# A change to a kernel

A Trainium2 kernel in raw Bass. Each change is traced through the code before it is run; then its result is given, and at the end why.

## The inputs

From the reference program:

~~~python
D_MODEL = 1024
BATCH = 1
SEQ = 1024
DEPTH = 1
MEM_LEN = 256
LN_EPS = 1e-5
DN_ALPHA = (2.0 * DEPTH) ** 0.25
DN_BETA = (8.0 * DEPTH) ** -0.25
DIL_GROUPS = ((128, 1), (512, 4), (2048, 16))
N_DIL_GROUPS = 3
DIL_HEADS = 4
DIL_HEAD_DIM = 128
DIL_WIDTH = DIL_HEADS * DIL_HEAD_DIM
DIL_GROUP_COLS = N_DIL_GROUPS * DIL_HEADS * DIL_HEAD_DIM
DIL_QKV_COLS = 3 * DIL_GROUP_COLS
DIL_BLOCK = 128
REL_BUCKETS = 32
REL_MAX_DIST = 2048
HG_HEADS = 4
HG_DK = 128
HG_DV = 128
HG_WIDTH = HG_HEADS * HG_DV
HG_COLS = 4 * HG_WIDTH
HG_I_OFF = DIL_QKV_COLS + HG_WIDTH
HG_CHUNK = 64
MEM_HEADS = 4
MEM_HEAD_DIM = 128
MEM_WIDTH = MEM_HEADS * MEM_HEAD_DIM
N_BRANCHES = 3
GATE_COLS = N_BRANCHES * D_MODEL
IN_COLS = DIL_QKV_COLS + HG_COLS + MEM_WIDTH + GATE_COLS
IN_SPLITS = (DIL_QKV_COLS, DIL_QKV_COLS + HG_COLS, DIL_QKV_COLS + HG_COLS + MEM_WIDTH)
PEER_HEADS = 8
PEER_N_KEYS = 128
PEER_N_EXPERTS = PEER_N_KEYS * PEER_N_KEYS
PEER_DHALF = 128
PEER_DKEY = 2 * PEER_DHALF
def setup_inputs(seed: int = 0) -> dict:
    key = jax.random.key(seed)
    ks = jax.random.split(key, 18)
    f32 = jnp.float32
    def nrm(k, shape, scale):
        return jax.random.normal(k, shape, f32) * scale
    col_scale = np.ones((IN_COLS,), np.float32)
    col_scale[2 * DIL_GROUP_COLS:3 * DIL_GROUP_COLS] = DN_BETA
    col_scale[HG_I_OFF:HG_I_OFF + HG_WIDTH] = DN_BETA
    mem_scale = np.concatenate([np.ones((MEM_WIDTH,)), np.full((MEM_WIDTH,), DN_BETA)]).astype(np.float32)
    d_inv = D_MODEL ** -0.5
    return {
        'x': nrm(ks[0], (BATCH, SEQ, D_MODEL), 1.0),
        'mem': nrm(ks[1], (BATCH, MEM_LEN, D_MODEL), 1.0),
        'w_in': nrm(ks[2], (DEPTH, D_MODEL, IN_COLS), d_inv) * jnp.asarray(col_scale),
        'b_gate': nrm(ks[3], (DEPTH, GATE_COLS), 0.1),
        'w_mem_kv': nrm(ks[4], (DEPTH, D_MODEL, 2 * MEM_WIDTH), d_inv) * jnp.asarray(mem_scale),
        'rel_bias': nrm(ks[5], (REL_BUCKETS, N_DIL_GROUPS * DIL_HEADS), 0.3),
        'hgrn_lb': nrm(ks[6], (DEPTH + 1, HG_HEADS * HG_DK), 0.1),
        'hgrn_norm_w': 1.0 + nrm(ks[7], (DEPTH, HG_WIDTH), 0.05),
        'w_branch': nrm(ks[8], (DEPTH, N_BRANCHES, DIL_WIDTH, D_MODEL), DIL_WIDTH ** -0.5 * DN_BETA),
        'w_out': nrm(ks[9], (DEPTH, D_MODEL, D_MODEL), d_inv * DN_BETA),
        'ln1_g': 1.0 + nrm(ks[10], (DEPTH, D_MODEL), 0.05),
        'ln1_b': nrm(ks[11], (DEPTH, D_MODEL), 0.02),
        'w_peer_q': nrm(ks[12], (DEPTH, D_MODEL, PEER_HEADS * PEER_DKEY), d_inv),
        'peer_sub_keys': nrm(ks[13], (DEPTH, PEER_HEADS, 2, PEER_N_KEYS, PEER_DHALF), PEER_DHALF ** -0.5),
        'peer_u': nrm(ks[14], (DEPTH, PEER_N_EXPERTS, D_MODEL), d_inv),
        'peer_v': nrm(ks[15], (DEPTH, PEER_N_EXPERTS, D_MODEL), DN_BETA),
        'ln2_g': 1.0 + nrm(ks[16], (DEPTH, D_MODEL), 0.05),
        'ln2_b': nrm(ks[17], (DEPTH, D_MODEL), 0.02),
    }
def setup_inputs(seed=0):
    import zlib
    import numpy as np
    out = dict(_drawn_inputs(seed))
    spreads = {}
    factors = {'b_gate': 3.343, 'rel_bias': 3.58, 'hgrn_norm_w': 3.003, 'ln2_b': 2.881}
    for name, (base, spread) in spreads.items():
        noise = np.random.default_rng([zlib.crc32(name.encode()), seed]).standard_normal(out[name].shape)
        drawn = base * np.exp(spread * noise) if base else spread * noise
        out[name] = __import__('jax').numpy.asarray(drawn.astype(out[name].dtype))
    for name, factor in factors.items():
        out[name] = (out[name] * factor).astype(out[name].dtype)
    return out
~~~

## The kernel

This version passes the check below. Parts that the changes do not touch are left out, as marked.

~~~python
import math
from contextlib import ExitStack
import numpy as np
import concourse.bass as bass
from concourse import mybir
F32 = mybir.dt.float32
F32R = mybir.dt.float32r
U32 = mybir.dt.uint32
ALU = mybir.AluOpType
ACT = mybir.ActivationFunctionType
AX = mybir.AxisListType.X
P = 128
S = 1024
D = 1024
KD = D // P
HALF = 512
NHALF = S // HALF
NB = HALF // P
NH = 4
# ... lines 20 to 22 left out
CH = 64
NCH = HALF // CH
PH = 8
TOPK = 16
SLOTS = PH * TOPK
ALPHA = 2.0 ** 0.25
EPS = 1e-5
SCALE = 128.0 ** -0.5
# ... lines 31 to 33 left out
BUCKET_MAX_DIST = 2048
NBLK = NHALF * NB
U_ROWS = 8
# ... lines 37 to 46 stand in the diff
G_OUT = E_MID * (D // P) // E_ROWS
G_PQ = G_OUT + E_OUT * (D // P // 2) // E_ROWS
C_Q, C_K, C_V = 0, G * NH * P, 2 * G * NH * P
# ... lines 50 to 60 left out
NT = T_PQ + 2 * PH
LATER = NT // 2 - T_MID // 2
# ... lines 63 to 75 left out
def shape_constants():
    onehot, mask = bucket_constants()
    s, c = np.arange(P)[:, None], np.arange(P)[None, :]
    causal = ((s <= c) & (s // CH == c // CH)).astype(np.uint32)
    resets = (np.arange(HALF) % CH != 0).astype(np.float32)
    return {
        "c_ident": np.eye(P, dtype=np.float32),
        "c_onehot": onehot,
        "c_mask": mask,
        "c_causal": np.tile(causal, (1, NB)),
# ... lines 86 to 92 stand in the diff
        self.sem = sem
        self.seed = seed
        self.names = names
        self.n = len(names)
        self.at = {name: i + 1 for i, name in enumerate(names)}
        assert len(self.at) == self.n, "two steps of one name"
        self.emitted = 0
    def after(self, name, it):
        return (it + self.seed) * self.n + self.at[name]
    def mark(self, name):
        assert self.names[self.emitted % self.n] == name, (self.names[self.emitted % self.n], name)
# ... lines 104 to 110 left out
        self.before = {}
# ... lines 112 to 139 left out
def layer(nc, A):
# ... lines 141 to 159 left out
    h1_d = dram("h1_d", (NHALF * NB, P, D))
# ... lines 161 to 163 left out
    with ctx:
# ... lines 165 to 167 left out
        top = [base, base]
        where = {}
        def at(name, shape, dt=F32, offset=None):
            size = (int(np.prod(shape[1:])) * 4 + 31) // 32 * 32
            if offset is None:
                offset = top[0]
            top[0] = offset + size
            top[1] = max(top[1], top[0])
            assert name not in where
            where[name] = offset
            return nc.alloc_sbuf_tensor_at(name, list(shape), dt, offset=offset)
# ... lines 179 to 185 stand in the diff
        resets = at("resets", [P, HALF])
        cols = at("cols", [P, 36])
        lbc = at("lbc", [P, 32])
# ... lines 189 to 226 left out
        r_side = top[0]
# ... lines 228 to 233 left out
        coefe = at("coefe", [P, SLOTS])
# ... lines 235 to 239 left out
        assert top[0] <= r_side
        macc = at("macc", [P, 2, HALF], offset=r_br)
        r_ln = top[0]
        res = at("res", [P, NB, D], offset=r_head)
        qst = [at(f"qst{t}", [P, HALF]) for t in range(2)]
        r_top = top[0]
        ln_g = at("ln_g", [P, D], offset=r_ln)
        ln_b = at("ln_b", [P, D])
# ... lines 248 to 254 stand in the diff
            t.iota = at("iota" + tag, [P, TOPK])
# ... lines 256 to 267 stand in the diff
            t.idxu = at("idxu" + tag, [P, SLOTS], U32)
            t.gex = at("gex" + tag, [P, PH, TOPK])
# ... lines 270 to 277 stand in the diff
        rows36 = at("rows36", [36, P])
        tab = at("tab", [P, G * NH, 2 * P])
        relb = at("relb", [BUCKETS, G * NH])
        sk_n = at("sk_n", [P, 2 * PH, P])
        sk_t = at("sk_t", [P, 2 * PH, P])
        mem_n = at("mem_n", [P, 2, D])
        mem_t = at("mem_t", [P, KD, MEM])
# ... lines 285 to 292 stand in the diff
        res2 = at("res2", [P, D])
        g2 = at("g2", [P, D])
# ... lines 295 to 309 stand in the diff
        PJ = [0, 1, 6]
        banks = Banks(JOBS, [2, 3, 4, 5])
        const_in = sem("const_in")
# ... lines 313 to 325 left out
        waited = sem("waited")
        PE = Steps(sem("pe_head"), PE_HEAD)
        V = Steps(sem("dve_head"), DVE_HEAD)
        AC = Steps(sem("act_head"), ACT_HEAD)
# ... lines 330 to 334 left out
        MV = Steps(sem("mid_dve"), "g0 g1 a1 g2 a2 hi lo".split())
# ... lines 336 to 350 left out
        TK = Steps(sem("topk_dve"), [f"{n}{q}" for q in range(4) for n in
# ... lines 352 to 354 left out
        qp_out = [sem(f"qp_out{i}") for i in range(2)]
        o_split = sem("o_split")
        tk_in, tk_out = sem("tk_in"), sem("tk_out")
# ... lines 358 to 364 left out
        par_in = sem("par_in")
        pk_in = [sem(f"pk_in{i}") for i in range(2)]
        h1_in, h1_raised = sem("h1_in"), sem("h1_raised")
        res2_in = sem("res2_in")
        u_in = [sem(f"u_in{i}") for i in range(U_ROWS)]
        v_in = [sem(f"v_in{i}") for i in range(V_TILES)]
# ... lines 371 to 373 left out
        hot_one, hot_ready, hot_scaled = sem("hot_one"), sem("hot_ready"), sem("hot_scaled")
        turned, paired, build_out = sem("turned"), sem("paired"), sem("build_out")
        closed, summed = sem("closed"), sem("summed")
# ... lines 377 to 383 left out
            return t.rearrange("p (r j) -> p r j", r=dil)
        def apart(eng):
            eng.sem_inc(waited, 1)
# ... lines 387 to 400 stand in the diff
        def edge_value(g, hf, h):
            per = 32 if g == 0 else 16
# ... lines 403 to 407 left out
        def _(sp):
            for b in range(2):
                sp.sem_inc(w_saved[b], 32)
            sp.dma_start(ident[:, :], A["c_ident"]).then_inc(const_in, 16)
            sp.dma_start(keys[:, :], A["c_keys"]).then_inc(const_in, 16)
            sp.dma_start(onehot[:, :, :], A["c_onehot"]).then_inc(const_in, 16)
            sp.dma_start(maskr[:, :, :], A["c_mask"]).then_inc(const_in, 16)
            sp.dma_start(relb[:, :], A["rel_bias"]).then_inc(const_in, 16)
            sp.dma_start(rows36[0:24, :], A["b_gate"].rearrange("l (a p) -> (l a) p", p=P)).then_inc(const_in, 16)
            sp.dma_start(rows36[24:32, :], A["hgrn_lb"].rearrange("l (a p) -> (l a) p", p=P)).then_inc(const_in, 16)
            sp.dma_start(rows36[32:36, :], A["hgrn_norm_w"].rearrange("l (a p) -> (l a) p", p=P)).then_inc(const_in, 16)
            sp.dma_start(mean_m[:, :], A["c_mean"]).then_inc(const_in, 16)
            sp.dma_start(causal[:, :], A["c_causal"]).then_inc(const_in, 16)
            sp.dma_start(resets[:, :], A["c_resets"]).then_inc(const_in, 16)
            sp.dma_start(sk_n[:, :, :], A["peer_sub_keys"].rearrange("l h t n k -> n (l h t) k")).then_inc(setup_in, 16)
            sp.dma_start(mem_n[:, :, :], A["mem"].rearrange("b (m p) d -> p (b m) d", p=P)).then_inc(setup_in, 16)
# ... lines 424 to 433 left out
            with nc.allow_non_contiguous_dma(reason="rows of a diagonal-constant block"):
                for g in range(2):
                    for h in range(NH):
                        src = bass.AP(tensor=bias_skew.tensor, offset=(g * NH + h) * P * 384 + P - 1, ap=[[383, P], [1, 2 * P]])
                        sp.dma_start(tab[:, g * NH + h, :], src).then_inc(setup_dma, 16)
                        n += 1
                for h in range(NH):
                    for u in range(4):
                        src = bass.AP(tensor=bias_skew.tensor, offset=(2 * NH + h) * P * 384 + 31, ap=[[383, 32], [32, 2], [1, 32]])
# ... lines 443 to 480 left out
            def load_queries(hf, tb, q):
                it = NB * hf + tb
                sp.wait_ge(TP.sem, TP.after(f"s{(q - 2) % 4}", it - (q < 2)))
                apart(sp)
                sp.dma_start(tk_tiles[hf].qs[q % 2][:, :, :],
                             qp_d[hf, 4 * q:4 * q + 4, :, bass.ds(P * tb, P)].rearrange("a p t -> p a t")).then_inc(qs_in[q % 2], 16)
# ... lines 487 to 539 left out
            def second_half():
# ... lines 541 to 553 left out
                sp.wait_ge(tk_out, 32 * NB + 32)
# ... lines 555 to 562 left out
            for hf in range(NHALF):
# ... lines 564 to 568 left out
                sp.dma_start(h1_d[NB * hf:NB * hf + NB].rearrange("b p d -> p b d"), res[:, :, :]).then_inc(h1_out, 16)
# ... lines 570 to 574 left out
            def load_picks(n):
                sp.dma_start(pidx[n % 2][:, :], idx_d[n]).then_inc(pk_in[n % 2], 16)
# ... lines 577 to 610 stand in the diff
                        sp.wait_ge(FV.sem, FV.after("sb", p - 2))
                        sp.dma_start(out_d[0, P * (p - 2):P * (p - 1), :], res2[:, :]).then_inc(p_out, 16)
# ... lines 613 to 619 stand in the diff
        @block.gpsimd
        def _(pool):
# ... lines 622 to 629 left out
            def split_hi_lo(b, m):
# ... lines 631 to 634 left out
                pool.tensor_tensor(out=w_hi[b][:, :, :], in0=w_raw[b][:, :, :],
                                   in1=zero1[:, :].unsqueeze(2).to_broadcast([P, KD, P]), op=ALU.add).then_inc(w_split[b], 1)
# ... lines 637 to 651 left out
            for hf in range(NHALF):
                t0 = LATER * hf
# ... lines 654 to 677 left out
        def _(pe):
# ... lines 679 to 718 left out
            def tile(n, hi, lo, k_n, out, ready=False):
                b, m = n
                if ready:
                    pe.wait_ge(hi_in[b], 16 * (m - NT // 2) + 16)
                else:
                    pe.wait_ge(w_split[b], 2 * (m - hf * (T_MID // 2)) + 3)
                for k in range(k_n):
                    first = pe.matmul(out, w_hi[b][:, k, :], hi[:, k, :], start=(k == 0), stop=False)
                    if k == 0:
                        first.then_inc(w_used[1 - b], 1)
                    pe.matmul(out, w_hi[b][:, k, :], lo[:, k, :], start=False, stop=False)
                if ready:
                    pe.wait_ge(lo_in[b], 16 * (m - NT // 2) + 16)
                else:
                    pe.wait_ge(w_split[b], 2 * (m - hf * (T_MID // 2)) + 4)
                for k in range(k_n):
                    last = pe.matmul(out, w_lo[b][:, k, :], hi[:, k, :], start=False, stop=(k == k_n - 1))
                    if ready and k == 0:
                        last.then_inc(hi_used[b], 1)
                return last
# ... lines 739 to 747 left out
            def scores_of(hf, tb, q, bank, emptied):
                tk, it = tk_tiles[hf], NB * hf + tb
                pe.wait_ge(tk_in, 32 * hf + 32)
                pe.wait_ge(qs_in[q % 2], 32 * it + 16 * (q // 2) + 16)
                pe.wait_ge(TK.sem, TK.after(*emptied))
                for n in range(4):
                    last = pe.matmul(ps[bank][:, P * n:P * n + P], tk.qs[q % 2][:, n, :], tk.skt[:, 4 * q + n, :], start=True, stop=True)
                last.then_inc(*TP.mark(f"s{q}"))
            for hf in range(NHALF):
                t0 = hf * NT // 2
# ... lines 758 to 760 left out
                with pe.Fori(0, NH) as h:
# ... lines 762 to 847 left out
                    for j in range(2):
                        out = bank(f"u{j}")
                        for n in range(4):
                            c = 2 * n + j
                            r0 = CH * j
# ... lines 853 to 934 left out
                with pe.Fori(0, KD // 2) as e:
# ... lines 936 to 939 left out
                    for t in range(2):
                        pe.wait_ge(OA.sem, OA.after(f"c{t}", it))
                        pe.wait_ge(OV.sem, OV.after(f"r{t}", it - 1))
                        transposes(ps[2 + t], [mixt[:, t, P * b:P * b + P] for b in range(NB)]).then_inc(*OP.mark(f"T{t}"))
# ... lines 944 to 946 left out
                with pe.Fori(0, PH // 2) as e2:
                    for e, t in ((2 * e2 + u, t) for u in range(2) for t in range(2)):
                        it = PH * hf + e
                        pe.wait_ge(QA.sem, QA.after(f"c{t}", it - 1))
                        tile((t, t0 + T_PQ // 2 + e), x_hi, x_lo, KD, ps[t][:, :]).then_inc(*QP.mark(f"Q{t}"))
# ... lines 952 to 954 left out
            def turn(n):
                pe.wait_ge(key_ready, n + 1)
                pe.wait_ge(u_coef, n + 1)
                item = turn_item(n)
                if item >= 2:
                    pe.wait_ge(build_out, item - 1)
                transposes(build_bank(item), [key_f[:, 0, :], key_f[:, 1, :], coef[:, :]]).then_inc(turned, 1)
            def raise_h1(n):
                pe.wait_ge(h1_in, 16 * n)
                for c in range(2):
# ... lines 965 to 993 stand in the diff
                if i < NTILE - 1 or p < NBLK:
# ... lines 995 to 1018 stand in the diff
            for st in (MA, OA, LA, XA, QA, TA):
                act.sem_inc(st.sem, st.n)
            for g in range(G):
                act.sem_inc(spilled[g], 32)
            for t in range(2):
                act.sem_inc(qp_out[t], 16)
            act.wait_ge(setup_pe, 1)
            act.activation(cols[:, :], ps[0][:, 0:36], ACT.Copy).then_inc(setup_act, 1)
# ... lines 1027 to 1030 left out
            for q in range(4):
                act.wait_ge(setup_pe, 5 + q)
                act.activation(sk_t[:, 4 * q:4 * q + 4, :].rearrange("p a n -> p (a n)"), ps[4 + q % 2][:, :], ACT.Copy).then_inc(setup_act, 1)
            for q in range(4):
                act.wait_ge(setup_pe, 9 + q)
                act.activation(mem_t[:, 2 * q:2 * q + 2, :].rearrange("p a m -> p (a m)"), ps[6 + q % 2][:, :], ACT.Copy).then_inc(setup_act, 1)
            act.wait_ge(setup_pe, 13)
            for j in range(2):
                act.activation(km[:, 2 * j:2 * j + 2, :].rearrange("p a m -> p (a m)"), ps[j][:, :], ACT.Copy).then_inc(setup_act, 1)
            act.wait_ge(setup_pe, 14)
            for m in range(2):
                act.activation(vm[:, m, :], ps[2 + m][:, :], ACT.Copy).then_inc(setup_act, 1)
# ... lines 1043 to 1053 left out
            def gate_exps(hf, tb):
                act.wait_ge(TK.sem, TK.after("gsub3", NB * hf + tb))
                act.activation(tk_tiles[hf].gex[:, :, :], tk_tiles[hf].gex[:, :, :], ACT.Exp).then_inc(*TA.mark("ex"))
            def store_topk(hf, tb):
                it = NB * hf + tb
                act.wait_ge(TK.sem, TK.after("gate", it))
                apart(act)
                act.dma_start(idx_d[bass.ds(it, 1)].rearrange("a p k -> (a p) k"), tk_tiles[hf].idxu[:, :]).then_inc(tk_out, 16)
                act.dma_start(gate_d[bass.ds(it, 1)].rearrange("a p k -> (a p) k"), tk_tiles[hf].gout[:, :]).then_inc(tk_out, 16)
# ... lines 1063 to 1065 left out
            for hf in range(NHALF):
                t0 = hf * NT // 2
                split_hi(2 * hf)
                cross(act, boundary(hf, 0))
                with act.Fori(0, NH) as h:
# ... lines 1071 to 1086 left out
                    def exps(g, i, source, tag):
                        for b in range(NB):
                            act.activation(prob[i][:, b, :], source(b), ACT.Exp, bias=stat[:, g, 0, b:b + 1],
                                           scale=(SCALE if tag == "m" else 1.0), accum_out=stat[:, g, 1, b:b + 1]).then_inc(*AC.mark(f"x{tag}_{b}"))
# ... lines 1091 to 1233 left out
                def query(e, t):
                    it = PH * hf + e
                    act.wait_ge(QP.sem, QP.after(f"Q{t}", it))
                    act.wait_ge(qp_out[t], 16 * it + 16)
                    act.activation(qst[t][:, :], ps[t][:, :], ACT.Copy).then_inc(*QA.mark(f"c{t}"))
                    act.wait_ge(QA.sem, QA.after(f"c{t}", it))
                    apart(act)
                    act.dma_start(qp_d[hf, bass.ds(2 * e + t, 1)].rearrange("a p k -> (a p) k"), qst[t][:, :]).then_inc(qp_out[t], 16)
# ... lines 1242 to 1244 left out
                with act.Fori(1, PH) as e:
                    weight_hi(0, t0 + T_PQ // 2 + e)
                    query(e - 1, 1)
                    weight_hi(1, t0 + T_PQ // 2 + e)
                    query(e, 0)
                query(PH - 1, 1)
                if hf == 1:
                    e_gelus()
                cross(act, boundary(hf, 4))
                if hf == 0:
# ... lines 1255 to 1273 stand in the diff
            def root(n):
# ... lines 1275 to 1301 stand in the diff
            dve.sem_inc(V.sem, V.n)
            for st in (MV, OV, LV, XV, TK):
                dve.sem_inc(st.sem, st.n)
            dve.sem_inc(u_dots, U_ROWS)
            dve.sem_inc(tk_out, 32)
# ... lines 1307 to 1310 left out
            for g in range(G):
                last = dve.tensor_tensor(out=brow[:, g, :], in0=ps[1 + g][0:NH, 0:384], in1=maskr[:, g, :], op=ALU.add)
# ... lines 1313 to 1355 left out
            def topk(hf, tb, q, part, bank):
# ... lines 1357 to 1438 left out
            def topk_gates(hf, tb):
                tk, it = tk_tiles[hf], NB * hf + tb
                dve.wait_ge(TA.sem, TA.after("ex", it))
                dve.tensor_reduce(out=tk.gsm[:, 0, :], in_=tk.gex[:, :, :], axis=AX, op=ALU.add).then_inc(*TK.mark("gsum"))
                dve.wait_ge(TK.sem, TK.after("gsum", it))
                dve.reciprocal(tk.gsm[:, 1, :], tk.gsm[:, 0, :]).then_inc(*TK.mark("grec"))
                dve.wait_ge(TK.sem, TK.after("grec", it))
                dve.tensor_tensor(out=tk.gout[:, :].rearrange("p (h k) -> p h k", h=PH), in0=tk.gex[:, :, :],
                                  in1=tk.gsm[:, 1, :].unsqueeze(2).to_broadcast([P, PH, TOPK]), op=ALU.mult).then_inc(*TK.mark("gate"))
# ... lines 1448 to 1462 left out
            for hf in range(NHALF):
# ... lines 1464 to 1638 left out
                for b in range(3):
                    part = slice(NH * b, NH * b + NH)
# ... lines 1641 to 1684 left out
                for tb in range(NB):
                    dve.wait_ge(LV.sem, LV.after(f"st{tb}", hf))
                    apart(dve)
                    dve.bn_aggr(out=bmv[:, tb, 0:2], in_=bst[:, tb, :, :]).then_inc(*LV.mark(f"ag{tb}"))
# ... lines 1689 to 1692 left out
                for tb in range(NB):
                    dve.wait_ge(LV.sem, LV.after("rc", hf))
                    dve.tensor_scalar(out=res[:, tb, :], in0=res[:, tb, :], scalar1=bmv[:, tb, 0:1], scalar2=bmv[:, tb, 3:4],
                                      op0=ALU.subtract, op1=ALU.mult).then_inc(*LV.mark(f"nm{tb}"))
                for tb in range(NB):
                    dve.wait_ge(LV.sem, LV.after(f"nm{tb}", hf))
                    dve.tensor_tensor(out=res[:, tb, :], in0=res[:, tb, :], in1=ln_g[:, :], op=ALU.mult).then_inc(*LV.mark(f"sg{tb}"))
                for tb in range(NB):
                    dve.wait_ge(LV.sem, LV.after(f"sg{tb}", hf))
                    dve.tensor_tensor(out=res[:, tb, :], in0=res[:, tb, :], in1=ln_b[:, :], op=ALU.add).then_inc(*LV.mark(f"sb{tb}"))
                split_lo(2 * hf + 1)
                cross(dve, boundary(hf, 3))
                if hf == 1:
                    with dve.Fori(0, PH // 2) as e:
# ... lines 1707 to 1710 left out
                    cross(dve, boundary(hf, 5))
            def split_keys(n):
# ... lines 1713 to 1735 stand in the diff
                dve.wait_ge(u_in[k % U_ROWS], 16 * (dots_before(n, k) // U_ROWS) + 16)
                dve.tensor_tensor_reduce(out=u_ring[:, k % U_ROWS, :], in0=u_ring[:, k % U_ROWS, :], in1=h1_up[:, :, :].rearrange("p c n -> p (c n)"),
                                         scale=1.0, scalar=0.0, op0=ALU.mult, op1=ALU.add, accum_out=coef[:, k:k + 1]).then_inc(u_dots, 1)
            def coefficients(n):
                dve.wait_ge(u_gelu, n)
                dve.tensor_tensor(out=coef[:, :], in0=coef[:, :], in1=pgate[n % 2][:, :], op=ALU.mult).then_inc(u_coef, 1)
            def add_rows(n):
                dve.wait_ge(closed, n + 1)
                dve.wait_ge(res2_in, 16 * n + 16)
                for c in range(2):
                    r = res2[:, HALF * c:HALF * c + HALF]
                    last = dve.scalar_tensor_tensor(out=r, in0=r, scalar=ALPHA, in1=ps[2 * (n % 2) + c][:, :], op0=ALU.mult, op1=ALU.add)
                last.then_inc(summed, 1)
            def finish(n, part):
                if part == 0:
                    dve.wait_ge(summed, n + 1)
                    for c in range(2):
                        last = dve.bn_stats(out=bst2[:, c, :], in_=res2[:, HALF * c:HALF * c + HALF])
                    last.then_inc(*FV.mark("st"))
                elif part == 1:
                    dve.wait_ge(FV.sem, FV.after("st", n))
                    dve.bn_aggr(out=bmv2[:, 0:2], in_=bst2[:, :, :]).then_inc(*FV.mark("ag"))
                    dve.wait_ge(FV.sem, FV.after("ag", n))
                    dve.tensor_scalar(out=bmv2[:, 2:3], in0=bmv2[:, 1:2], scalar1=EPS, scalar2=None, op0=ALU.add).then_inc(*FV.mark("ep"))
                elif part == 2:
                    dve.wait_ge(FA.sem, FA.after("sq", n))
                    dve.reciprocal(bmv2[:, 3:4], bmv2[:, 3:4]).then_inc(*FV.mark("rc"))
                    dve.wait_ge(FV.sem, FV.after("rc", n))
                    dve.tensor_scalar(out=res2[:, :], in0=res2[:, :], scalar1=bmv2[:, 0:1], scalar2=bmv2[:, 3:4],
                                      op0=ALU.subtract, op1=ALU.mult).then_inc(*FV.mark("nm"))
                elif part == 3:
                    dve.wait_ge(par_in, 32)
                    dve.wait_ge(FV.sem, FV.after("nm", n))
                    dve.tensor_tensor(out=res2[:, :], in0=res2[:, :], in1=g2[:, :], op=ALU.mult).then_inc(*FV.mark("sg"))
                else:
# ... lines 1771 to 1799 stand in the diff
    import concourse.bacc as bacc
    from concourse.bass_utils import run_bass_kernel_spmd
    nc = bacc.Bacc("TRN2", target_bir_lowering=False, num_devices=1)
    arrays = {f"in_{n}": np.ascontiguousarray(inputs[n]) for n in _INS}
    arrays |= {f"in_{n}": a for n, a in shape_constants().items()}
    aps = {n[3:]: nc.dram_tensor(n, a.shape, mybir.dt.from_np(a.dtype), kind="ExternalInput").ap() for n, a in arrays.items()}
    aps["out"] = nc.dram_tensor("out_0", (1, S, D), F32, kind="ExternalOutput").ap()
# ... lines 1807 to 1809 left out
~~~

## The check

Each version is built for the chip and then run in the instruction-level simulator with its race detector on. The run must end, and the outputs must be finite and agree with the reference within bounds. A version can fail by a data race, a semaphore race, a deadlock, NaN or inf, wrong values, a read of memory that it has not written, or a refusal by the build. The simulator fills memory that was never written with NaN and refuses most reads of bytes that still belong to an earlier tile. The race detector takes semaphore waits and drains, with what follows from them, as order. Queue order serves between TensorE's matmuls and transposes, except in the row-tile case below; on another engine it does not order a compute instruction's write after an earlier compute instruction's read, whatever the distance. It also counts as data races, when nothing orders them, two engines on one PSUM bank and 32-partition quadrant, reads included; two matmuls from different row tiles of one tiling mode into one bank and quadrant; and two Pool instructions in which different Q7 cores both read or both write the same 16 partitions, the cores being counted from each operand's start partition. A wait on an engine's compute instruction covers its earlier compute instructions. Most reads of SBUF or PSUM bytes last written under another tensor's name are refused, padding included.

## Change 1, to the kernel above

~~~diff
--- before.py
+++ after.py
@@ -37,10 +37,12 @@
 V_TILES = 4
 TOK = 4
 NTILE = P // 2
-NSUB = 2 * P // TOK
-NPAIR = NSUB // 2
-T_SUB = NSUB - 3
-DOT_SUBS = NSUB - 6
+NSUB = P // TOK
+HALF_T = NTILE // 2
+ROWS = 2 * P
+DOT_TILES = HALF_T - 4
+TURN_TILE = HALF_T - 2
+PICK_TILE = HALF_T // 2
 E_ROWS = 4
 E_GROUPS = SLOTS // E_ROWS
 E_MID, E_OUT, E_PQ = 8, 8, 8
@@ -86,7 +88,7 @@
         "c_resets": np.tile(resets, (P, 1)),
         "c_mean": np.full((P, P), 1.0 / P, np.float32),
         "c_iota": np.tile(np.arange(TOPK, dtype=np.float32), (P, 1)),
-        "c_keys": np.tile(np.arange(P, dtype=np.float32), (P, 1)),
+        "c_keys": np.tile(np.arange(P + NTILE, dtype=np.float32) % P, (P, 1)),
     }
 class Steps:
     def __init__(self, sem, names, seed=1):
@@ -179,7 +181,7 @@
         def over(name, other, shape):
             return nc.alloc_sbuf_tensor_at(name, list(shape), F32, offset=where[other])
         ident = at("ident", [P, P])
-        keys = at("keys", [P, P])
+        keys = at("keys", [P, P + NTILE])
         r_c = top[0]
         mean_m = at("mean_m", [P, P])
         causal = at("causal", [P, HALF], U32)
@@ -248,7 +250,7 @@
         mixt = at("mixt", [P, 2, HALF])
         bst = at("bst", [P, NB, 2, 6])
         bmv = at("bmv", [P, NB, 4])
-        def topk_tiles(tag, offset):
+        def topk_tiles(tag, offset, rest=None):
             t = Tiles()
             t.skt = at("skt" + tag, [P, 2 * PH, P], offset=offset)
             t.qs = [at(f"qs{i}{tag}", [P, 4, P]) for i in range(2)]
@@ -256,12 +258,16 @@
             t.vals = at("vals" + tag, [P, 4, TOPK])
             t.inds = at("inds" + tag, [P, 4, TOPK], U32)
             t.indf = at("indf" + tag, [P, 4, TOPK])
-            t.left = at("left" + tag, [P, 4, P])
+            follow = top[0]
+            t.left = at("left" + tag, [P, 4, P], offset=rest)
             t.cand = at("cand" + tag, [P, 2, TOPK, TOPK])
             t.cleft = at("cleft" + tag, [P, 2, TOPK * TOPK])
             t.pick = over("pick" + tag, "cand" + tag, [P, 4 * TOPK, TOPK])
             t.best = at("best" + tag, [P, PH, TOPK])
             t.pos = at("pos" + tag, [P, PH, TOPK], U32)
+            if rest is not None:
+                assert top[0] <= rest + 2 * D * 4
+                top[0] = follow
             t.posu = at("posu" + tag, [P, 2, 2, TOPK], U32)
             t.posf = at("posf" + tag, [P, 2, 2, TOPK])
             t.got = at("got" + tag, [P, 2, 2, TOPK])
@@ -270,8 +276,7 @@
             t.gsm = at("gsm" + tag, [P, 2, PH])
             t.gout = at("gout" + tag, [P, SLOTS])
             return t
-        r_c1 = r_c + P * P * 4
-        tk_tiles = [topk_tiles("_side", r_side), topk_tiles("_own", r_c1)]
+        tk_tiles = [topk_tiles("_side", r_side)]
         onehot = at("onehot", [BUCKETS, G, 384], offset=r_head)
         maskr = at("maskr", [NH, G, 384])
         brow = at("brow", [NH, G, 384])
@@ -285,8 +290,7 @@
         wkv = at("wkv", [P, KD, HALF])
         wvv = over("wvv", "x_hi", [P, KD, HALF])
         x_n = [at("x_n0", [P, NB, D], offset=r_side), at("x_n1", [P, NB, D], offset=r_top)]
-        table = [at(f"table{i}", [P, P, P], offset=r_c + P * P * 4 * i) for i in range(2)]
-        assert where["gout_own"] + 4 * SLOTS <= top[0]
+        table = at("table", [P, ROWS, P], offset=r_c)
         u_ring = at("u_ring", [P, U_ROWS, D])
         v_ring = at("v_ring", [P, V_TILES, D])
         h1 = at("h1", [P, D])
@@ -295,15 +299,17 @@
         b2 = at("b2", [P, D])
         pidx = [at(f"pidx{i}", [P, SLOTS], U32) for i in range(2)]
         pgate = [at(f"pgate{i}", [P, SLOTS]) for i in range(2)]
-        by_slot = [at(f"by_slot{i}", [P, 3, P]) for i in range(2)]
-        hot1 = [at(f"hot1_{i}", [P, TOK, NTILE]) for i in range(2)]
+        by_slot = at("by_slot", [P, 3, P])
+        hot1 = [at(f"hot1_{i}", [P, TOK, P]) for i in range(2)]
         hot2 = [at(f"hot2_{i}", [P, TOK, P]) for i in range(2)]
         bst2 = at("bst2", [P, 2, 6])
         bmv2 = at("bmv2", [P, 4])
         assert top[0] <= where["coefe"]
-        key_u = at("key_u", [P, 2, SLOTS], U32, offset=where["coefe"] + 4 * SLOTS)
-        key_f = at("key_f", [P, 2, SLOTS])
+        key_u = at("key_u", [P, 2, SLOTS], U32, offset=where["hot2_0"])
+        key_f = at("key_f", [P, 2, SLOTS], offset=where["hot2_1"])
         coef = coefe
+        tk_tiles.append(topk_tiles("_own", where["table"] + 3 * HALF_T * P * 4, where["g2"]))
+        assert top[0] <= where["table"] + 4 * HALF_T * P * 4
         ps = [ctx.enter_context(nc.psum_tensor(f"ps{i}", [P, HALF], F32)) for i in range(6)]
         h1_up = ctx.enter_context(nc.psum_tensor("h1_up", [P, 2, HALF], F32))
         ps += [h1_up[:, c, :] for c in range(2)]
@@ -387,14 +393,32 @@
         def dots_before(n, k):
             return SLOTS * (n - 1) + k
         def turn_item(n):
-            return (NPAIR + 1) * n - (n > 0)
-        def pair_item(n, b):
-            last = b == NPAIR - 1 and n + 1 < NBLK
-            return (NPAIR + 1) * n + 1 + b + last
+            return (NSUB + 1) * n
+        def pair_item(n, sub):
+            return (NSUB + 1) * n + 1 + sub
         def build_bank(item):
             return ps[4 + item % 2]
-        def dots_by(sub):
-            return min(SLOTS, -(-SLOTS * (sub + 1) // DOT_SUBS))
+        def first_row(n):
+            return HALF_T * ((7 + 5 * n) % 8)
+        def row_of(n, i1):
+            return (first_row(n) + (i1 + NTILE * (n % 2)) % P) % ROWS
+        def tile_key(p, i):
+            late = i // HALF_T
+            return i % HALF_T + HALF_T * (((0, 3), (2, 1))[p % 2][late])
+        def dots_by(n, at_tile):
+            if n == 1:
+                done = -(-SLOTS * 3 // 4 * (at_tile + 1) // DOT_TILES) + SLOTS // 4
+            elif at_tile < 0:
+                done = 2 * (at_tile + HALF_T + 1)
+            else:
+                done = NTILE + -(-(SLOTS - NTILE) * (at_tile + 1) // DOT_TILES)
+            return min(SLOTS, done)
+        TOPK_TILE = HALF_T // 2
+        def topk_at(tile):
+            c = tile - TOPK_TILE
+            return (c // 16, c // 4 % 4, c % 4) if 0 <= c < 16 * NB else None
+        def score_bank(tb, q):
+            return (2 if TOPK_TILE + 16 * tb + 4 * q < NTILE else 4) + q % 2
         def cross(eng, n):
             eng.drain().then_inc(stage, 1)
             eng.wait_ge(stage, 3 * n)
@@ -577,34 +601,35 @@
                 sp.dma_start(pgate[n % 2][:, :], gate_d[n]).then_inc(pk_in[n % 2], 16)
             def load_h1(n):
                 sp.dma_start(h1[:, :], h1_d[n]).then_inc(h1_in, 16)
-            def load_values(j):
-                first = P * (NTILE * (j // NTILE % 2) + j % NTILE)
+            def load_values(p, i):
+                j = NTILE * p + i
+                first = P * tile_key(p, i)
                 sp.wait_ge(v_used, j + 1)
                 sp.dma_start(v_ring[:, j % V_TILES, :], v_tab[first:first + P, :]).then_inc(v_in[j % V_TILES], 16)
             load_picks(0)
             load_picks(1)
             load_h1(1)
             load_topk(1)
+            load_queries(1, 0, 0)
+            load_queries(1, 0, 1)
             for p in range(NBLK + 1):
                 for i in range(NTILE):
+                    part = topk_at(NTILE * p + i + 3)
+                    if part and part[2] == 0 and part[:2] > (0, 1):
+                        load_queries(1, *part[:2])
                     if p == 0 and i == 4:
-                        for c in range(10):
-                            load_queries(1, c // 4, c % 4)
-                            if c == 3:
-                                sp.wait_ge(h1_raised, 1)
-                                load_h1(2)
-                                load_picks(2)
-                                sp.dma_start(res2[:, :], h1_d[0]).then_inc(res2_in, 16)
-                                sp.dma_start(g2[:, :], A["ln2_g"].to_broadcast([P, D])).then_inc(par_in, 16)
-                                sp.dma_start(b2[:, :], A["ln2_b"].to_broadcast([P, D])).then_inc(par_in, 16)
-                    if p == 0 and i in range(4, 28, 4):
-                        c = 9 + i // 4
-                        load_queries(1, c // 4, c % 4)
-                    if i == 40 and p + 3 < NBLK:
+                        sp.wait_ge(turned, 1)
+                        load_picks(2)
+                        sp.wait_ge(h1_raised, 1)
+                        load_h1(2)
+                        sp.dma_start(res2[:, :], h1_d[0]).then_inc(res2_in, 16)
+                    if i == PICK_TILE + HALF_T and p + 3 < NBLK:
                         sp.wait_ge(h1_raised, p + 2)
                         load_h1(p + 3)
                         if p == 1:
                             sp.wait_ge(tk_out, 32 * NB * 2 + 32)
+                            sp.dma_start(g2[:, :], A["ln2_g"].to_broadcast([P, D])).then_inc(par_in, 16)
+                            sp.dma_start(b2[:, :], A["ln2_b"].to_broadcast([P, D])).then_inc(par_in, 16)
                         sp.wait_ge(turned, p + 2)
                         load_picks(p + 3)
                     if i == 24 and p >= 2:
@@ -613,7 +638,7 @@
                     if i == 44 and p >= 2:
                         sp.wait_ge(p_out, 16 * (p - 1))
                         sp.dma_start(res2[:, :], h1_d[p - 1]).then_inc(res2_in, 16)
-                    load_values(NTILE * p + i)
+                    load_values(p, i)
             sp.wait_ge(FV.sem, FV.after("sb", NBLK - 1))
             sp.dma_start(out_d[0, P * (NBLK - 1):P * NBLK, :], res2[:, :]).then_inc(p_out, 16)
             sp.wait_ge(p_out, 16 * NBLK)
@@ -965,29 +990,27 @@
                     last = pe.matmul(h1_up[:, c, :], ident[:, :], h1[:, HALF * c:HALF * c + HALF], start=True, stop=True)
                 last.then_inc(h1_raised, 1)
             def pair(n, sub):
-                g = NSUB * n + sub
-                item = pair_item(n, sub // 2)
-                pe.wait_ge(hot_ready, g + 1)
-                pe.wait_ge(hot_scaled, g + 1)
-                if sub % 2 == 0 and item >= 2:
+                item = pair_item(n, sub)
+                pe.wait_ge(hot_ready, NSUB * n + sub + 1)
+                pe.wait_ge(hot_scaled, NSUB * n + sub + 1)
+                if item >= 2:
                     pe.wait_ge(build_out, item - 1)
                 for m in range(TOK):
-                    c = NTILE * (TOK * (sub % 2) + m)
-                    last = pe.matmul(build_bank(item)[:, c:c + NTILE], hot2[g % 2][:, m, :], hot1[g % 2][:, m, :], start=True, stop=True)
+                    last = pe.matmul(build_bank(item)[:, P * m:P * m + P], hot2[sub % 2][:, m, :], hot1[sub % 2][:, m, :], start=True, stop=True)
                 last.then_inc(paired, 1)
             def values_of(p, i):
                 j = NTILE * p + i
-                i1 = NTILE * (p % 2) + i
-                if i == 0 and p < NBLK:
-                    pe.wait_ge(build_out, pair_item(p, NPAIR // 2 - 1) + 1)
-                    if p >= 2:
-                        pe.wait_ge(summed, p - 1)
-                if i == 0 and p >= 1:
-                    pe.wait_ge(build_out, pair_item(p - 1, NPAIR - 1) + 1)
+                i1 = tile_key(p, i)
                 pe.wait_ge(v_in[j % V_TILES], 16 * (j // V_TILES) + 16)
                 for n in range(max(p - 1, 0), min(p, NBLK - 1) + 1):
+                    if n == p and i == 0:
+                        pe.wait_ge(build_out, pair_item(p, NSUB - 1) + 1)
+                        if p >= 2:
+                            pe.wait_ge(summed, p - 1)
+                        elif p == 1:
+                            pe.wait_ge(TK.sem, TK.after("rest3", NB + 2))
                     for c in range(2):
-                        last = pe.matmul(ps[2 * (n % 2) + c][:, :], table[n % 2][:, i1, :], v_ring[:, j % V_TILES, HALF * c:HALF * c + HALF],
+                        last = pe.matmul(ps[2 * (n % 2) + c][:, :], table[:, row_of(n, i1), :], v_ring[:, j % V_TILES, HALF * c:HALF * c + HALF],
                                          start=(n == p and i == 0), stop=(n == p - 1 and i == NTILE - 1))
                         if n == p - 1 and i == NTILE - 1 and c == 1:
                             last.then_inc(closed, 1)
@@ -995,24 +1018,25 @@
                     last.then_inc(v_used, 1)
             turn(0)
             raise_h1(1)
-            for n in range(NBLK):
-                for sub in range(NSUB):
-                    if n == 0 and sub % 4 == 0:
-                        tb, q = sub // 16, sub // 4 % 4
-                        scores_of(1, tb, q, 2 + q % 2, (f"rest{(q - 2) % 4}", NB + tb - (q < 2)))
-                    pair(n, sub)
-                    if sub >= NSUB // 2:
-                        values_of(n, sub - NSUB // 2)
-                    elif n:
-                        values_of(n - 1, sub + NSUB // 2)
-                    if sub == T_SUB and n + 1 < NBLK:
-                        turn(n + 1)
-                        if n + 2 < NBLK:
-                            raise_h1(n + 2)
-            for i in range(NTILE // 2, NTILE):
-                values_of(NBLK - 1, i)
-            for i in range(NTILE):
-                values_of(NBLK, i)
+            for sub in range(NSUB):
+                pair(0, sub)
+            for p in range(NBLK + 1):
+                for i in range(NTILE):
+                    part = topk_at(NTILE * p + i)
+                    if part and part[2] == 0:
+                        tb, q = part[:2]
+                        if p == 1:
+                            pe.wait_ge(build_out, pair_item(1, NSUB - 1) + 1)
+                        scores_of(1, tb, q, score_bank(tb, q), (f"rest{(q - 2) % 4}", NB + tb - (q < 2)))
+                    if i == TURN_TILE and p + 1 < NBLK:
+                        if p == 1:
+                            pe.wait_ge(TK.sem, TK.after("rest3", 2 * NB - 1))
+                        turn(p + 1)
+                        if p + 2 < NBLK:
+                            raise_h1(p + 2)
+                    if i >= HALF_T and p + 1 < NBLK:
+                        pair(p + 1, i - HALF_T)
+                    values_of(p, i)
         @block.scalar
         def _(act):
             act.sem_inc(AC.sem, AC.n)
@@ -1255,19 +1279,29 @@
                     cross(act, boundary(hf, 5))
             def turn_out(n):
                 act.wait_ge(turned, n + 1)
-                act.activation(by_slot[n % 2][:, :, :].rearrange("p a t -> p (a t)"), build_bank(turn_item(n))[:, 0:3 * P], ACT.Copy).then_inc(build_out, 1)
+                if n:
+                    act.wait_ge(hot_ready, NSUB * n)
+                act.activation(by_slot[:, :, :].rearrange("p a t -> p (a t)"), build_bank(turn_item(n))[:, 0:3 * P], ACT.Copy).then_inc(build_out, 1)
             def scale(n, sub):
-                g = NSUB * n + sub
-                t0 = TOK * (sub % NPAIR)
-                act.wait_ge(hot_one, g + 1)
+                t0 = TOK * sub
+                act.wait_ge(hot_one, NSUB * n + sub + 1)
                 for m in range(TOK):
-                    last = act.activation(hot1[g % 2][:, m, :], hot1[g % 2][:, m, :], ACT.Copy, scale=by_slot[n % 2][:, 2, t0 + m:t0 + m + 1])
+                    last = act.activation(hot1[sub % 2][:, m, :], hot1[sub % 2][:, m, :], ACT.Copy, scale=by_slot[:, 2, t0 + m:t0 + m + 1])
                 last.then_inc(hot_scaled, 1)
-            def pair_out(n, b):
-                half, t0 = (n + 2 * b // NPAIR) % 2, 2 * TOK * (b % (NPAIR // 2))
-                act.wait_ge(paired, NSUB * n + 2 * b + 2)
-                act.activation(table[n % 2][:, NTILE * half:NTILE * half + NTILE, t0:t0 + 2 * TOK].rearrange("p i t -> p t i"),
-                               build_bank(pair_item(n, b))[:, :].rearrange("p (t i) -> p t i", i=NTILE), ACT.Copy).then_inc(build_out, 1)
+            def pair_out(n, sub):
+                t0, r0 = TOK * sub, first_row(n)
+                near = min(P, ROWS - r0)
+                src = build_bank(pair_item(n, sub))[:, :].rearrange("p (t i) -> p t i", i=P)
+                act.wait_ge(paired, NSUB * n + sub + 1)
+                if n == 0 and sub == 0:
+                    for t in range(2):
+                        act.wait_ge(qp_out[t], 16 * PH * NHALF + 16)
+                if n == 2 and sub == 0:
+                    act.wait_ge(tk_out, 32 * NBLK + 32)
+                last = act.activation(table[:, r0:r0 + near, t0:t0 + TOK].rearrange("p i t -> p t i"), src[:, :, 0:near], ACT.Copy)
+                if near < P:
+                    last = act.activation(table[:, 0:P - near, t0:t0 + TOK].rearrange("p i t -> p t i"), src[:, :, near:P], ACT.Copy)
+                last.then_inc(build_out, 1)
             def gelus(n):
                 act.wait_ge(u_dots, dots_before(n + 1, 0) + U_ROWS)
                 act.activation(coef[:, :], coef[:, :], ACT.Gelu).then_inc(u_gelu, 1)
@@ -1275,27 +1309,29 @@
                 act.wait_ge(FV.sem, FV.after("ep", n))
                 act.activation(bmv2[:, 3:4], bmv2[:, 2:3], ACT.Sqrt).then_inc(*FA.mark("sq"))
             turn_out(0)
-            for n in range(NBLK):
-                for sub in range(NSUB):
-                    scale(n, sub)
-                    if sub % 2 == 0 and n + sub:
-                        if sub:
-                            pair_out(n, sub // 2 - 1)
-                        else:
-                            pair_out(n - 1, NPAIR - 1)
-                    if sub == T_SUB + 1 and n + 1 < NBLK:
-                        turn_out(n + 1)
-                    if sub == DOT_SUBS + 1 and n + 1 < NBLK:
-                        gelus(n + 1)
-                    if sub == 38 and n >= 2:
-                        root(n - 2)
-                    if n == 0 and sub % 16 == 15:
-                        gate_exps(1, sub // 16)
-                        store_topk(1, sub // 16)
-                if n == 0:
-                    act.wait_ge(tk_out, 32 * NBLK + 32)
-            pair_out(NBLK - 1, NPAIR - 1)
-            root(NBLK - 2)
+            for sub in range(NSUB):
+                scale(0, sub)
+                if sub:
+                    pair_out(0, sub - 1)
+            for p in range(NBLK + 1):
+                for i in range(NTILE):
+                    if i == 0 and p < NBLK:
+                        pair_out(p, NSUB - 1)
+                    if i == 4 and p >= 2:
+                        root(p - 2)
+                    done = NTILE * p + i - TOPK_TILE
+                    if done in range(16, 16 * NB + 1, 16):
+                        gate_exps(1, done // 16 - 1)
+                    if done in range(18, 16 * NB + 3, 16):
+                        store_topk(1, done // 16 - 1)
+                    if i == DOT_TILES and p + 1 < NBLK:
+                        gelus(p + 1)
+                    if i == TURN_TILE and p + 1 < NBLK:
+                        turn_out(p + 1)
+                    if i >= HALF_T and p + 1 < NBLK:
+                        scale(p + 1, i - HALF_T)
+                        if i > HALF_T:
+                            pair_out(p + 1, i - HALF_T - 1)
             root(NBLK - 1)
         @block.vector
         def _(dve):
@@ -1713,23 +1749,23 @@
                 dve.wait_ge(pk_in[n % 2], 32 * (n // 2) + 32)
                 if n:
                     dve.wait_ge(turned, n)
+                    dve.wait_ge(paired, NSUB * n)
                 dve.tensor_scalar(out=key_u[:, 0, :], in0=pidx[n % 2][:, :], scalar1=7, scalar2=None, op0=ALU.logical_shift_right)
                 dve.tensor_scalar(out=key_u[:, 1, :], in0=pidx[n % 2][:, :], scalar1=P - 1, scalar2=None, op0=ALU.bitwise_and).then_inc(key_split, 1)
                 dve.wait_ge(key_split, n + 1)
                 dve.tensor_copy(key_f[:, :, :], key_u[:, :, :]).then_inc(key_ready, 1)
             def hots(n, sub):
-                g = NSUB * n + sub
-                half, t0 = (n + sub // NPAIR) % 2, TOK * (sub % NPAIR)
-                def of(a, width):
-                    return by_slot[n % 2][:, a, t0:t0 + TOK].unsqueeze(2).to_broadcast([P, TOK, width])
+                t0 = TOK * sub
+                def of(a):
+                    return by_slot[:, a, t0:t0 + TOK].unsqueeze(2).to_broadcast([P, TOK, P])
+                def numbers(first):
+                    return keys[:, first:first + P].unsqueeze(1).to_broadcast([P, TOK, P])
                 if sub == 0:
                     dve.wait_ge(build_out, turn_item(n) + 1)
-                if g >= 2:
-                    dve.wait_ge(paired, g - 1)
-                dve.tensor_tensor(out=hot1[g % 2][:, :, :], in0=keys[:, NTILE * half:NTILE * half + NTILE].unsqueeze(1).to_broadcast([P, TOK, NTILE]),
-                                  in1=of(0, NTILE), op=ALU.is_equal).then_inc(hot_one, 1)
-                dve.tensor_tensor(out=hot2[g % 2][:, :, :], in0=keys[:, :].unsqueeze(1).to_broadcast([P, TOK, P]),
-                                  in1=of(1, P), op=ALU.is_equal).then_inc(hot_ready, 1)
+                if NSUB * n + sub >= 2:
+                    dve.wait_ge(paired, NSUB * n + sub - 1)
+                dve.tensor_tensor(out=hot1[sub % 2][:, :, :], in0=numbers(NTILE * (n % 2)), in1=of(0), op=ALU.is_equal).then_inc(hot_one, 1)
+                dve.tensor_tensor(out=hot2[sub % 2][:, :, :], in0=numbers(0), in1=of(1), op=ALU.is_equal).then_inc(hot_ready, 1)
             def dot(n, k):
                 if k == 0:
                     dve.wait_ge(h1_raised, n)
@@ -1771,29 +1807,38 @@
                     dve.wait_ge(FV.sem, FV.after("sg", n))
                     dve.tensor_tensor(out=res2[:, :], in0=res2[:, :], in1=b2[:, :], op=ALU.add).then_inc(*FV.mark("sb"))
             split_keys(0)
-            for n in range(NBLK):
-                for sub in range(NSUB):
-                    hots(n, sub)
-                    if n == 0:
-                        topk(1, sub // 16, sub // 4 % 4, sub % 4, 2 + sub // 4 % 2)
-                        if sub % 16 == 15:
-                            topk_gates(1, sub // 16)
-                    if n >= 2:
-                        if sub == 33:
-                            add_rows(n - 2)
-                        elif sub in (35, 36, 39, 40, 41):
-                            finish(n - 2, (35, 36, 39, 40, 41).index(sub))
-                    if n + 1 < NBLK:
-                        for k in range(dots_by(sub - 1) if sub else 0, dots_by(sub)):
-                            dot(n + 1, k)
-                        if sub == DOT_SUBS:
-                            split_keys(n + 1)
-                        if sub == T_SUB:
-                            coefficients(n + 1)
-            for n in range(NBLK - 2, NBLK):
-                add_rows(n)
-                for part in range(5):
-                    finish(n, part)
+            for sub in range(NSUB):
+                hots(0, sub)
+                dot(1, sub)
+            for p in range(NBLK + 1):
+                for i in range(NTILE):
+                    if i >= HALF_T and p + 1 < NBLK:
+                        hots(p + 1, i - HALF_T)
+                    done = NTILE * p + i - TOPK_TILE
+                    if done in range(16, 16 * NB + 1, 16):
+                        topk_gates(1, done // 16 - 1)
+                    part = topk_at(NTILE * p + i)
+                    if part:
+                        topk(1, *part, score_bank(*part[:2]))
+                    if p >= 2:
+                        if i == 1:
+                            add_rows(p - 2)
+                        elif i in (3, 4, 7, 8, 9):
+                            finish(p - 2, (3, 4, 7, 8, 9).index(i))
+                    n = p + 1 + (i >= HALF_T)
+                    if n < NBLK and i - NTILE * (i >= HALF_T) < DOT_TILES:
+                        now = i - NTILE * (i >= HALF_T)
+                        first = SLOTS // 4 if n == 1 and i == 0 else 0 if i == HALF_T else dots_by(n, now - 1)
+                        for k in range(first, dots_by(n, now)):
+                            dot(n, k)
+                    if p + 1 < NBLK:
+                        if i == PICK_TILE + 8:
+                            split_keys(p + 1)
+                        if i == DOT_TILES:
+                            coefficients(p + 1)
+            add_rows(NBLK - 1)
+            for part in range(5):
+                finish(NBLK - 1, part)
 _INS = ["x", "mem", "w_in", "b_gate", "w_mem_kv", "rel_bias", "hgrn_lb", "hgrn_norm_w", "w_branch", "w_out",
         "ln1_g", "ln1_b", "w_peer_q", "peer_sub_keys", "peer_u", "peer_v", "ln2_g", "ln2_b"]
 def kernel(**inputs):
~~~

### Trace

1. The hunks in order.
   - Constants: NSUB=32, HALF_T=32, ROWS=256, DOT_TILES=28, TURN_TILE=30, PICK_TILE=16.
   - `c_keys`/`keys` widen to 192 columns.
   - `topk_tiles` gains `rest`. The `_own` set moves to `table`+49152, with `left`..`pos` over g2/b2.
   - Two tables become one of 256 rows.
   - `by_slot` is single, `hot1` is 128 wide, and key_u/key_f lie over hot2_0/hot2_1.
   - The helpers `pair_item`, `first_row`, `row_of`, `tile_key`, `dots_by`, `topk_at` and `score_bank` change.
   - The SP, PE, ACT and DVE schedules of the tail are rewritten. They touch banks 2 to 5 and build_out, paired, hot_*, turned, tk_out, qp_out and TK.

2. Space. `table` takes 256·128·4 = 131072 bytes, the same as two of 65536.
   - `_own` after its offset: skt 8192, qs 4096, iota 64, vals/inds/indf 768, then posu/posf/got 768, idxu/gex/gout 1536, gsm 64. The sum is 15488, within the 16384 that `4 * HALF_T * P * 4` allows.
   - The part at g2: left 2048, cand 2048, cleft 2048, best 512, pos 512. The sum is 7168, within 8192.
   - Against `where["coefe"]`, hot1 adds 2048 and by_slot gives back 1536. Keys add 256 more, which may shift both sides. The lines that place coefe are left out, so the slack cannot be formed; the growth is small.

3. Do the keys match the rows? For odd n, `numbers(64)` reads 64..127 and then 0..63, so column l holds key (l+64)%128. `row_of` uses (i1+64)%128. For even n both are the identity. `tile_key` gives p even: 0–31 then 96–127; p odd: 64–95 then 32–63. Any two adjacent passes cover all 128 keys once. The pair product is [i2, i1] per token, 4·128 = 512 columns, one bank. `near` is 32 for n=0, 64 for n=3 and 96 for n=6; the rest wraps to row 0. The values are right.

4. Can a table write hit live rows? In chunks of 32 rows, block 0 holds 7,0,1,2; block 1 holds 4,5,6,7; block 2 holds 1,2,3,4. Each block is consumed in local order 0,3,2,1. While block 1 is written (p=0, i≥32), block 0's chunk 7 (local 0) has been read. While block 2 is written (p=1, i≥32), block 0 needs only chunk 0, and block 1 needs 7, 6 and 5. Generally, block n starts at f. Block n-1 still needs f+4..f+6 and block n-2 needs f+7, so the writes to f..f+3 miss them. `pair(p + 1, 0)` is issued after `values_of(p, 31)`, and ACT waits on `paired`, which covers those earlier TensorE reads.

5. Does block n's first read follow its last write? `values_of(p, 0)` waits `pair_item(p, NSUB - 1) + 1`; for p=0 that is 33. ACT increments are turn_out(0) as 1 and pair_out(0,0..31) as 2..33, the last at p=0, i=0. Turn 1 is item 33, and block 1's last pair is item 65, target 66. The item parity alternates banks 4 and 5, and each item waits for `item - 1`. The counts agree.

6. Chunk 3 is `_own`. Blocks 0 and 1 never touch it; block 2 does. `pair_out(2, 0)` waits tk_out 32·8+32 = 288. The last store is at done=66, tile 82 (p=1, i=18), before ACT reaches p=1, i=33. That store waits `gate`, which covers DVE and, through the score waits, PE. The g2/b2 loads at p=1, i=48 also follow tk_out 288, and finish(0) part 3 needs them at p=2, i=8. Both overlays close.

7. PSUM. Scores for tiles below 64 use banks 2 and 3 while block 0 accumulates in banks 0 and 1. Block 1 starts on banks 2 and 3 after `TK.after("rest3", NB + 2)`, the last of tb=2. tb=3 starts at tile 64 on banks 4 and 5 after build_out 66. turn(2), item 66, waits rest3 of iteration 7. `score_bank` is the same function on PE and DVE. No two engines meet in a bank.

8. `by_slot` has one buffer. Can turn_out(n) overwrite it while scale or hots of n-1 reads? DVE is covered by `hot_ready` ≥ 32n. ACT's own reads are not ordered by its queue for the detector. However, `turned` n+1 follows pair(n-1, 31) on PE, which waited `hot_scaled` 32n. Closed.

9. key_u/key_f over hot2. split_keys(n) waits `paired` ≥ 32n, so hot2 is no longer read. hots(n,0) waits turn_out(n), which follows the transposes of key_f, and key_ready precedes those. hot2 is rewritten whole before it is read. Closed.

10. Dots. For n=1, 32 come before the passes; tile 0 does 32..35, and tile 27 reaches 32+96 = 128. For n≥2, i=32 does 0..1, i=63 reaches 64, and the next pass starts at `dots_by(n, -1)` = 64 and reaches 128 at tile 27. dot(p+2, 0) waits h1_raised p+2, whose matmuls follow turn(p+1), so coef is free. turn waits u_coef, so h1_up is free before it is raised again. Picks 2, 3 and 4 are issued at p=0 i=4, p=0 i=48 and p=1 i=48, ahead of their first dots at p=0, 1 and 2, i=32. Picks 4 follow tk_out 288.

11. Cycles? At tile 32 DVE issues hots(1,0), then the gates, which wait for `ex`. ACT's gate_exps at tile 32 stands before scale(1,0) and needs only gsub3 of tile 31. The store is at tile 34. It needs scale(1,1), hence hots(1,1), at tile 33. DVE's write of idxu for the next tb would stall it only in part 0 (tile 32). The body of `topk` is left out; idxu is the end product of a query, and parts 1 to 3 (tiles 33 to 35) all resolve. At tile 64 ACT does pair_out(1,31) before gate_exps, with PE's pair(1,31) already issued. No cycle is visible.

12. SP. load_queries(1,0,0) waits s2 of iteration 3, and (1,0,1) waits s3 of iteration 3, both from the first half. The load for (0,2) at tile 21 waits s0 of tile 16, and PE needs only values already issued. The wait for the second half's qp_d stores would be in omitted lines; the old first loads came after four seeded value loads, which added no order either. qst may lie under the table: pair_out(0,0) waits 16·8·2+16 = 272, seed 16 plus 16 stores of 16. Exact.

13. Output. closed(p-2) precedes add_rows at i=1, and PE at p, i=0 waits summed p-1. Its earlier work does not depend on DVE's i=1. root at ACT i=4 follows `ep` at DVE i=4, and `sq` is used at i=7. SP stores at i=24 and reloads res2 at i=44. Block 7 finishes after the loop. Counts close.

14. Weighing. Every printed dependence closes. The riskiest access is block 2's write into rows 96–127 over the own top-k tiles, closed by `act.wait_ge(tk_out, 32 * NBLK + 32)`. What remains is the unseen slack before coefe, the unseen part of topk that writes idxu, and what earlier lay under the moved `_own` tiles. A pass is forecast.

Verdict before the run: it passes the check (chance of passing: 79 in 100).

### Result

The version passed the check. It also gave the right result on a Trainium2 chip.

## Why change 1 passed

A near version failed with a data race:

~~~text
RaceCondition: Single-core race (core 0)
WRITE(table_166) without proper synchronization with prior op READ(qst0_125) that updates qp_out0 to 272, but this WRITE only waited on qp_out0 >= 256. The prior op is SDMA packets on HWDGE queue of Activation (qActDynamicHW) engines 0,1,2,3,4,5,6,7,8,9,10,11,12,13,14,15 (#62 on engine 0).
[cut]
~~~

From that version to this one:

~~~diff
--- before.py
+++ after.py
@@ -1294,4 +1294,7 @@
                 src = build_bank(pair_item(n, sub))[:, :].rearrange("p (t i) -> p t i", i=P)
                 act.wait_ge(paired, NSUB * n + sub + 1)
+                if n == 0 and sub == 0:
+                    for t in range(2):
+                        act.wait_ge(qp_out[t], 16 * PH * NHALF + 16)
                 if n == 2 and sub == 0:
                     act.wait_ge(tk_out, 32 * NBLK + 32)
~~~

The riskiest place is block 0's first copy into the single `table`. `first_row(0)` is 32·7 = 224, so `pair_out(0, 0)` starts with the highest rows. The near version's message shows that `table` overlaps `qst0`, the staging tile that `query` stores to `qp_d` by DMA.

`query` waits `qp_out[t]` at `16 * it + 16` before it refills the tile. For its last trip, it = 15, that is 256: the seed of 16 plus 15 stores. Nothing that orders ACT's first write of `table` then waits for the sixteenth store, whose completion brings the semaphore to 272. The message says exactly this: the read "updates qp_out0 to 272", while the write "only waited on qp_out0 >= 256".

The added lines wait for `16 * PH * NHALF + 16` = 16·8·2 + 16 = 272 on both tiles, ahead of ACT's first write of `table`. The rule comes from the message and from the Trainium skill's DMA page: only the full completion count shows that a DMA is done, and issuing it from ACT's own queue does not make a later ACT write wait for its read. The message names only `qst0`; the same hazard on `qst[1]` is likely.

The version with the wait passed the simulator and gave the right result on the chip.

The trace in hindsight. Step 12 decided it: it tied `pair_out(0,0)` to 272 and recounted the seed plus 16 stores. Its "qst may lie under the table" was a guess, since the offsets rest on left-out lines; the near version's message settles it for `qst0`.

Step 10's "ahead of their first dots at p=0, 1 and 2, i=32" has the tiles right. `dot` itself reads `u_ring`, not the picks; the code that fills `u_ring` is not printed, so a use of the picks there can only be inferred. The first printed use of picks 2, 3 and 4 is in `split_keys` at p=1, 2 and 3, i=24, also after their loads.

Steps 2 and 11 rested on the unseen place of `coefe` and the unseen body of `topk`. The pass settles the build, the absence of a deadlock and the `_own` overlay in this run.

To carry over. When a change lays a new tile over a staging tile that DMAs read, check that the first write waits for the full count of the last store. The loop's own reuse wait covers only the store before it.
